# A change to a kernel

A Trainium2 kernel in raw Bass. Each change is traced through the code before it is run; then its result is given, and at the end why.

## The inputs

From the reference program:

~~~python
D_MODEL = 1024
BATCH = 1
SEQ = 512
DEPTH = 1
DEC_BATCH = 1
DEC_SEQ = 1024
PAST_LEN = 128
HEAD_DIM = 64
N_HEADS = D_MODEL // HEAD_DIM
A_HEADS = N_HEADS // 2
A_KV_HEADS = 2
A_GROUP = A_HEADS // A_KV_HEADS
A_RADIUS = 128
B_HEADS = N_HEADS - A_HEADS
B_DILATIONS = ((128, 1), (512, 4), (2048, 16))
A_WIDTH = A_HEADS * HEAD_DIM
A_KV_WIDTH = A_KV_HEADS * HEAD_DIM
B_WIDTH = B_HEADS * HEAD_DIM
MIX_WIDTH = A_WIDTH + B_WIDTH
IN_WIDTH = A_WIDTH + 2 * A_KV_WIDTH + 3 * B_WIDTH
N_EXPERTS = 16
N_GROUPS = 4
EXPERTS_PER_GROUP = N_EXPERTS // N_GROUPS
TOP_K = 2
D_EXPERT = 256
D_SHARED = 256
DEEPNORM_ALPHA = (2 * DEPTH) ** 0.25
DEEPNORM_BETA = (8 * DEPTH) ** -0.25
LN_EPS = 1e-5
RMS_EPS = 1e-6
kernel_name = "hybrid_bidir_window_dilated_moe_encoder"
_drawn_inputs = setup_inputs
def setup_inputs(seed: int = 0) -> dict:
    key = jax.random.key(seed)
    ks = jax.random.split(key, 22)
    nrm = jax.random.normal
    f32 = jnp.float32
    col_scale = jnp.concatenate([
        jnp.ones((A_WIDTH + A_KV_WIDTH,), f32),
        jnp.full((A_KV_WIDTH,), DEEPNORM_BETA, f32),
        jnp.ones((2 * B_WIDTH,), f32),
        jnp.full((B_WIDTH,), DEEPNORM_BETA, f32)])
    return {
        "x_prompt": nrm(ks[0], (BATCH, SEQ, D_MODEL), f32),
        "x_sample": nrm(ks[1], (DEC_BATCH, DEC_SEQ, D_MODEL), f32),
        "w_in": nrm(ks[2], (DEPTH, D_MODEL, IN_WIDTH), f32) * D_MODEL ** -0.5 * col_scale,
        "sink_a": nrm(ks[3], (DEPTH, A_HEADS), f32),
        "norm_a": 1.0 + 0.02 * nrm(ks[4], (DEPTH, A_WIDTH), f32),
        "norm_b": 1.0 + 0.02 * nrm(ks[5], (DEPTH, B_WIDTH), f32),
        "w_out": nrm(ks[6], (DEPTH, MIX_WIDTH, D_MODEL), f32) * MIX_WIDTH ** -0.5 * DEEPNORM_BETA,
        "ln1_g": 1.0 + 0.02 * nrm(ks[7], (DEPTH, D_MODEL), f32),
        "ln1_b": 0.02 * nrm(ks[8], (DEPTH, D_MODEL), f32),
        "w_router": nrm(ks[9], (D_MODEL, N_EXPERTS), f32) * D_MODEL ** -0.5,
        "router_bias": 0.01 * nrm(ks[10], (N_EXPERTS,), f32),
        "w_gate": nrm(ks[11], (DEPTH, N_EXPERTS, D_MODEL, D_EXPERT), f32) * D_MODEL ** -0.5,
        "w_up": nrm(ks[12], (DEPTH, N_EXPERTS, D_MODEL, D_EXPERT), f32) * D_MODEL ** -0.5,
        "w_down": nrm(ks[13], (DEPTH, N_EXPERTS, D_EXPERT, D_MODEL), f32) * D_EXPERT ** -0.5 * DEEPNORM_BETA,
        "ws_gate": nrm(ks[14], (DEPTH, D_MODEL, D_SHARED), f32) * D_MODEL ** -0.5,
        "ws_up": nrm(ks[15], (DEPTH, D_MODEL, D_SHARED), f32) * D_MODEL ** -0.5,
        "ws_down": nrm(ks[16], (DEPTH, D_SHARED, D_MODEL), f32) * D_SHARED ** -0.5 * DEEPNORM_BETA,
        "ln2_g": 1.0 + 0.02 * nrm(ks[17], (DEPTH, D_MODEL), f32),
        "ln2_b": 0.02 * nrm(ks[18], (DEPTH, D_MODEL), f32),
    }
def setup_inputs(seed=0):
    import zlib
    import numpy as np
    out = dict(_drawn_inputs(seed))
    spreads = {}
    factors = {}
    for name, (base, spread) in spreads.items():
        noise = np.random.default_rng([zlib.crc32(name.encode()), seed]).standard_normal(out[name].shape)
        drawn = base * np.exp(spread * noise) if base else spread * noise
        out[name] = __import__('jax').numpy.asarray(drawn.astype(out[name].dtype))
    for name, factor in factors.items():
        out[name] = (out[name] * factor).astype(out[name].dtype)
    return out
~~~

## The kernel

This version passes the check below. Parts that the changes do not touch are left out, as marked.

~~~python
import numpy as np
import concourse.bass as bass
from concourse import mybir
from contextlib import ExitStack
FP32 = mybir.dt.float32
FP32R = mybir.dt.float32r
I32 = mybir.dt.int32
U32 = mybir.dt.uint32
ALU = mybir.AluOpType
ACT = mybir.ActivationFunctionType
AX = mybir.AxisListType
P = 128
D = 1024
KD = D // P
SEQS = ((0, 512), (512, 1024))
TOKENS = 1536
TILES = TOKENS // P
# ... lines 18 to 20 left out
NE = 16
# ... lines 22 to 28 left out
ST = 256
EARLY = 3
LATE = TOKENS // ST - EARLY
SLOT_TILES = (2 * TOKENS + NE * (ST - 1)) // ST // 2 * 2 + 2
# ... lines 33 to 40 left out
GROUPS = 9
LAST_GROUPS = 6
# ... lines 43 to 48 stand in the diff
    slopes = np.exp2(-8.0 * h / 16).astype(np.float32)
    p = np.arange(P)[:, None]
    hd8 = np.float32(8.0)
    def table(step, ok, slope, mult=None):
        t = -slope * np.abs(step).astype(np.float32)
        if mult is not None:
# ... lines 55 to 74 left out
def encoder_layer(nc, x, w_in, sink, norm_a, norm_b, w_out, ln1_g, ln1_b, w_router, router_bias,
# ... lines 76 to 79 left out
    x1_d = nc.dram_tensor("x1_scratch", (TOKENS, D), FP32, kind="Internal").ap()
    y_d = nc.dram_tensor("y_scratch", (SLOT_TILES * ST, D), FP32, kind="Internal").ap()
    ctx = ExitStack()
    with ctx:
        def isb(name, *shape):
            return ctx.enter_context(nc.sbuf_tensor(name, list(shape), I32))
# ... lines 86 to 117 left out
        two_i = isb("two_i", P, TILES, 2)
# ... lines 119 to 124 left out
        def split_pair(stack, name, words):
            return [stack.enter_context(nc.sbuf_tensor(name + part, [P, words], FP32R))
                    for part in ("_hi", "_lo")]
        def whole(t, w):
            return t[:].rearrange("p (k c) -> p k c", c=w)
        def plain(a):
            return a.bitcast(FP32)
        RAW = 2 * D + KD * D
# ... lines 133 to 167 left out
        with ExitStack() as phase:
# ... lines 169 to 174 left out
            c_work = phase.enter_context(nc.sbuf_tensor("c_work", [P, 12288], FP32))
            take, _ = cut(c_work)
            x1s = take(2, D)
            res = take(D)
            x1T = take(KD, P)
            odt = take(2, 3 * PAIRS * 2 * OW)
            om = take(2, D)
            xr = take(2, D)
# ... lines 183 to 190 left out
            bst = take(2, 6)
            mv = take(2, 2)
# ... lines 193 to 198 stand in the diff
        hx = take(2, 512)
        raw_gu = take(KD, 2 * DE)
        raw_d = take(2, D)
        slab = take(2, D)
        base = take(TILES, D)
        with ExitStack() as phase:
            r_work = phase.enter_context(nc.sbuf_tensor("r_work", [P, 2 * GU], FP32))
# ... lines 206 to 222 left out
            ej = take(SLOT_TILES)
            rq = take(2, TILES * 2)
# ... lines 225 to 234 stand in the diff
        move(2048)
        ln2g = take(D)
        ln2b = take(D)
        zb = take(D)
        zjunk = take(D)
        ob = slab
        zsum, minus_mean, mean_32, zvar, rstd2 = (tri[:, TILES * c:TILES * c + TILES] for c in range(5))
        bank = [ctx.enter_context(nc.psum_tensor(f"bank{b}", [P, 512], FP32)) for b in range(8)]
        names = """c_loaded x_ld0 x_ld1 xt_made xts_ready
            v_made v_ready vb_st0 vb_st1 proj_made proj_hi proj_ready dup_done dup_q ta_loaded t1_loaded t2_loaded
            v1_loaded v2_loaded qk_made biased exp_done pT_made pT_ready pv_made o_ready units_begun steps_begun steps_late zeros_ready y_zeroed
            o_st0 o_st1 o_st2 wo_loaded wr_loaded
            wv_ld0 wv_ld1 wv_hi wv_made xs_hi wraw_ld wq_hi wq_lo wo_hi wo_lo
# ... lines 248 to 258 stand in the diff
        for g in range(3):
            s0, L = SEQS[g > 0]
# ... lines 261 to 305 left out
        PLAN = proj_plan([(0, 5), (6, 11), (12, 17), (18, 24), (25, 31), (33, 41), (42, 51), (52, 61), (62, 71)])
        PLAN_LAST = proj_plan([(0, 5), (6, 11), (12, 16), (17, 21), (22, 25), (27, 31)])
# ... lines 308 to 310 left out
        def splits(last):
            end = group_end(PLAN_LAST if last else PLAN)
            return {end[0] + 2: 0} if last else {end[0] + 2: 0, end[3] + 2: 1, end[5] + 2: 2}
# ... lines 314 to 324 left out
                return u, i, last
            return (u - UNITS, i + 1, False) if not last else None
# ... lines 327 to 332 stand in the diff
        def _(sp):
            x_t = x.rearrange("(t p) d -> t p d", p=P)
# ... lines 335 to 340 left out
            def wait(sem, value):
                sp.wait_ge(S[sem], value)
                sp.sem_inc(S["steps_begun"], 1)
# ... lines 344 to 387 left out
            def dup(n, what, g, slot, keys):
                wait("proj_ready", n + 1)
                cols = slice(GT * g, GT * g + GT)
                for half in range(2):
                    rows = slice(HD * half, HD * half + HD)
                    for part in range(2):
                        src = plain(stage[part][rows, :])
# ... lines 395 to 511 left out
            def load_raw_gu(gate_w, up_w):
                sp.dma_start(raw_gu[:, :, 0:DE], gate_w.rearrange("(k p) f -> p k f", p=P)).then_inc(S["wg_ld"], 16)
                sp.dma_start(raw_gu[:, :, DE:2 * DE], up_w.rearrange("(k p) f -> p k f", p=P))\
                  .then_inc(S["wg_ld"], 16)
            def load_raw_d(w):
                sp.dma_start(raw_d, w.rearrange("(k p) n -> p k n", p=P)).then_inc(S["wd_ld"], 16)
# ... lines 518 to 537 left out
                c_step(t, t % 2, lambda d, t=t: 0 <= t + d < TILES)
            x1_two = x1_d.rearrange("(q h p) d -> q p h d", h=2, p=P)
# ... lines 540 to 548 stand in the diff
            first = sp.value_load(ej_i[0:1, 0:1], min_val=0, max_val=NE - 1)
            load_raw_gu(w_gate[first], w_up[first])
            sp.wait_ge(S["table_ready"], 1)
            more = sp.value_load(more_i[0:1, 0:1], min_val=MIN_PAIRS - 2, max_val=SLOT_TILES // 2 - 2)
            def load_d(j):
                e = sp.value_load(ej_i[0:1, bass.ds(j, 1)], min_val=0, max_val=NE - 1)
                sp.wait_ge(S["wd_lo"], j * 4 + 4)
                load_raw_d(w_down[e])
            def load_gu(j):
                e = sp.value_load(ej_i[0:1, bass.ds(j, 1)], min_val=0, max_val=NE - 1)
                sp.wait_ge(S["wg_lo"], j * KD + KD)
# ... lines 560 to 563 left out
            wait("wg_lo", (more * 2 + 5) * KD)
            load_raw_gu(ws_gate, ws_up)
            def load_late(n):
                wait("xgT_made", (more * 2 + (EARLY + 4 + n)) * 2)
                if n > 0:
                    sp.wait_ge(S["base_set"], 2 * (EARLY + n))
                for h in range(2):
                    sp.dma_start(xg[:, h, :], x1_d[ST * (EARLY + n) + P * h:ST * (EARLY + n) + P * h + P, :])\
                      .then_inc(S["late_ld"], 16)
# ... lines 573 to 575 left out
            wait("wd_lo", more * 8 + 20)
# ... lines 577 to 579 left out
            wait("wg_lo", (more * 2 + 6) * KD)
            sp.dma_start(ln2g, ln2_g.partition_broadcast(P)).then_inc(S["ln2_loaded"], 16)
            sp.dma_start(ln2b, ln2_b.partition_broadcast(P)).then_inc(S["ln2_loaded"], 16)
            out_st = (S["out_st0"], S["out_st1"])
            for t in range(TILES):
                sp.wait_ge(S["fin_ready"], t + 1)
# ... lines 586 to 589 left out
        def _(pe):
            def transposes(src, banks, sem):
                for c in range(KD):
                    last = nc.tensor.transpose(banks[c // 4][:, P * (c % 4):P * (c % 4) + P],
                                               src[:, P * c:P * c + P], ident)
                last.then_inc(sem, 1)
# ... lines 596 to 637 left out
            KEYS = {0: (3, 0), 24: (4, 2), 40: (6, 2)}
            QUERIES = {0: (1, 5), 8: (2, 5), 16: (3, 5), 24: (4, 5), 40: (5, 5), 56: (6, 5)}
            def qk(u, i, last):
                kind, half, q_hi, q_lo, k, n, tab, v = kinds[u]
                if u in KEYS:
                    first, per = KEYS[u]
                    pe.wait_ge(S["dup_done"], 64 * (first + (i * 3 if u else 0)))
                if u in QUERIES:
                    first, per = QUERIES[u]
                    pe.wait_ge(S["dup_q"], 128 * (first + i * 6))
# ... lines 648 to 652 left out
            def pT(u, i, last):
# ... lines 654 to 656 left out
                for c in sorted(range(len(v)), key=lambda c: -v[c][0]):
                    r = v[c][0]
                    end = nc.tensor.transpose(bank[2 + u % 2][0:r, P * c:P * c + P],
                                              prob[:, ring(u, last), at[c]:at[c] + r], ident)
                end.then_inc(S["pT_made"], 1)
            def pv(u, i):
# ... lines 663 to 669 left out
                for c, (r, rows) in enumerate(v):
                    end = nc.tensor.matmul(o, probT[0:r, u % 2, P * c:P * c + P], rows,
                                           start=c == 0, stop=c == len(v) - 1)
                if u % 4 == 3:
                    end.then_inc(S["pv_made"], 1)
# ... lines 675 to 682 left out
            def pair(i, last):
                for g in range(UNITS):
                    for u in ahead(g, last):
                        if (at := unit_at(u, i, last)) is not None:
                            qk(*at)
                    proj_steps(g, i, last)
                    if (at := unit_at(g + 1, i, last)) is not None:
# ... lines 690 to 700 left out
            def dxt(src, half, q, n):
                if n >= LATE0:
# ... lines 703 to 710 stand in the diff
                    pe.wait_ge(S["oT_lo"], TILES)
                if n == EARLY and half == 0:
                    pe.wait_ge(S["table_ready"], 1)
                transposes(src[:, half, :], bank[5:7] if n == 0 else bank[2:4], S["xgT_made"])
            def op(t, s, first=False, between=None):
                pe.wait_ge(S["oT_lo"], t + 1)
                if first:
# ... lines 718 to 721 left out
                if between is not None:
                    order.sort(key=lambda kc: kc[1])
                for k, c in order:
                    if between is not None and (k, c) == (0, 1):
                        between()
                    a, b = s * D + k * P, k * D + 512 * c
                    last = three(bank[c][:], oT_hi[:, a:a + P], oT_lo[:, a:a + P],
                                 wo_hi[:, b:b + 512], wo_lo[:, b:b + 512], k == 0, k == KD - 1)
                last.then_inc(S["op_made"], 1)
# ... lines 731 to 748 left out
            def c_step(t, s, ok, n):
# ... lines 750 to 756 left out
                if n == TILES - 2:
                    dxt(slab, 0, 0, 0)
# ... lines 759 to 768 left out
            def dgu(q, s, n, after=None):
                pe.wait_ge(S["xg_lo"], 2 * q + 2)
# ... lines 771 to 782 stand in the diff
                                     x_hi[:, k, :], x_lo[:, k, :], k == 0, k == KD - 1)
                    if f == 3:
                        last.then_inc(S["gx_made"], 1)
                    if after is not None:
                        after(f)
            def ddn(q, s, half, n):
                if half == 0:
                    pe.wait_ge(S["h_lo"], q + 1)
                    if n == 0 or EARLY <= n <= LATE0:
                        pe.wait_ge(S["wd_lo"], 4 if n == 0 else (q - (EARLY - 2)) * 4)
                if n > 0:
                    pe.wait_ge(S["y_read0" if half == 0 else "y_read1"], q)
                else:
                    pe.wait_ge(S["lg_ready"], TILES)
                for k in range(2):
                    for c in range(2):
                        a, b = s * 512 + k * 256 + half * P, k * D + 512 * c
                        last = three(bank[4 + 2 * half + c][:], h_hi[:, a:a + P], h_lo[:, a:a + P],
                                     wd_hi[:, b:b + 512], wd_lo[:, b:b + 512], k == 0, k == 1)
# ... lines 802 to 816 stand in the diff
                    ddn(q - 1, 1 - s, 0, n - 1)
                if not last:
                    dxt(src, 1, q + 1, n + 1)
                if down:
                    ddn(q - 1, 1 - s, 1, n - 1)
            pe.wait_ge(S["xg_lo"], 2)
            x1t(TILES - 2, 0, banks=bank[5:7])
# ... lines 824 to 827 left out
            pe.wait_ge(S["xg_lo"], 2 * EARLY)
# ... lines 829 to 835 left out
                                        start=False, stop=t == TILES - 1)
# ... lines 837 to 849 stand in the diff
            dxt(xg, 1, EARLY, EARLY)
# ... lines 851 to 857 left out
            for n in range(LATE):
                d_step(more * 2 + (EARLY + 4 + n), (n + 1) % 2, LATE0 + n)
            end = more * 2 + (EARLY + 4 + LATE - 1)
            for half in range(2):
                ddn(end, LATE % 2, half, LATE0 + LATE - 1)
        @block.scalar
        def _(act):
            def copy(o, i):
                return nc.scalar.activation(o, i, ACT.Copy)
            def two_banks(dst, banks, sem):
                copy(dst[:, 0:4, :], banks[0][:].rearrange("p (k c) -> p k c", c=P))
                copy(dst[:, 4:8, :], banks[1][:].rearrange("p (k c) -> p k c", c=P)).then_inc(sem, 1)
            vb_st = (S["vb_st0"], S["vb_st1"])
            for n, c in (("vb_st0", 16), ("vb_st1", 16), ("o_st0", 16), ("o_st1", 16), ("o_st2", 16),
                         ("y_st0", 16), ("y_st1", 16)):
                act.sem_inc(S[n], c)
# ... lines 874 to 916 left out
            STAGE_FREE = [("dup_q", 2), ("dup_q", 3), ("dup_done", 5), ("dup_q", 4), ("dup_done", 6),
                          ("dup_q", 5), ("dup_q", 6), ("dup_done", 7)]
            def stage_free(n, i):
                what, first = STAGE_FREE[n]
                if what == "dup_q":
                    act.wait_ge(S["dup_q"], 128 * (i * 6 + first))
                else:
                    act.wait_ge(S["dup_done"], 64 * (i * 3 + first))
# ... lines 925 to 941 left out
            def pair(i, last):
                end = group_end(PLAN_LAST if last else PLAN)
# ... lines 944 to 994 left out
            def high(dst, at, step, banks, sem):
                view = dst[:].rearrange("p (k c) -> p k c", c=step)[:, at // step:at // step + KD,
                                                                  at % step:at % step + P]
                copy(view[:, 0:4, :], banks[0][:].rearrange("p (k c) -> p k c", c=P))
                copy(view[:, 4:8, :], banks[1][:].rearrange("p (k c) -> p k c", c=P)).then_inc(sem, 1)
            def oT_high(t, s):
                act.wait_ge(S["oT_made"], t + 1)
                high(oT_hi, s * D, P, bank[5:7], S["oT_hi"])
# ... lines 1003 to 1005 left out
            def x1t(t, banks=bank[2:4]):
                act.wait_ge(S["x1T_made"], t + 1)
                two_banks(x1T, banks, S["x1T_ready"])
# ... lines 1009 to 1017 stand in the diff
                    norm(2, 0)
# ... lines 1019 to 1024 left out
                if ok(-3):
                    x1t(t - 3)
# ... lines 1027 to 1033 stand in the diff
                nc.scalar.activation(w[0][:, bass.ds(k * 512, 512)], raw_gu.rearrange("p k f -> p (k f)")
                                     [:, bass.ds(k * 512, 512)], ACT.Copy).then_inc(S["wg_hi"], 1)
# ... lines 1036 to 1045 left out
            act.wait_ge(S["wg_ld"], 32)
# ... lines 1047 to 1057 left out
            def gu_split(q, s, n):
                act.wait_ge(S["wg_ld"], (q - (EARLY - 2)) * 32)
# ... lines 1060 to 1062 left out
                act.wait_ge(S["gx_made"], q - 1)
                for k in range(KD):
                    gu_high(0, k, w_gu[gu_slot(s, n)])
            def dn_split(q, n):
                if n == 0:
                    act.wait_ge(S["wd_ld"], 16)
                    act.wait_ge(S["op_made"], TILES)
                else:
                    act.wait_ge(S["wd_ld"], (q - (EARLY - 2)) * 16)
                    act.wait_ge(S["dx_made"], 2 * q)
                flat = raw_d.rearrange("p k n -> p (k n)")
                for c in range(4):
                    copy(wd_hi[:, 512 * c:512 * c + 512], flat[:, 512 * c:512 * c + 512]).then_inc(S["wd_hi"], 1)
            def y_rows(q, half):
                act.wait_ge(S["dx_made"], 2 * q + half + 1)
                if half == 0:
                    act.wait_ge(S["gcol_ready"], q - (EARLY - 1))
                act.wait_ge(S["y_st0" if half == 0 else "y_st1"], (q - (EARLY - 1)) * 16)
                for c in range(2):
                    last = nc.scalar.activation(slab[:, half, 512 * c:512 * c + 512], bank[4 + 2 * half + c][:],
                                                ACT.Copy, scale=gcol[:, half:half + 1])
                last.then_inc(S["y_read0" if half == 0 else "y_read1"], 1)
                act.wait_ge(S["y_read0" if half == 0 else "y_read1"], q + 1)
                act.dma_start(y_t[2 * q + (half - 2 * EARLY)], slab[:, half, :])\
                   .then_inc(S["y_st0" if half == 0 else "y_st1"], 16)
            def base_set(tile, rows):
                for h in range(2):
                    nc.scalar.activation(base[:, 2 * tile + h, :], rows[:, h, :], ACT.Copy, scale=ALPHA)\
# ... lines 1091 to 1098 stand in the diff
                    gu_split(q + 1, 1 - s, n + 1)
                if n == 0:
                    dn_split(0, 0)
                    lg(TILES - 2)
                    x1t(TILES - 1, banks=bank[5:7])
# ... lines 1104 to 1115 stand in the diff
                    nc.scalar.activation(score.rearrange("p t e -> p (t e)"), logits.rearrange("p t e -> p (t e)"),
                                         ACT.Exp, scale=-1.0).then_inc(S["lgexp_done"], 1)
                if last:
                    act.wait_ge(S["wg_lo"], (q - (EARLY - 2)) * KD - (LATE - 1) * KD)
                    act.sem_inc(S["steps_late"], 1)
                    for t in range(2):
# ... lines 1122 to 1142 stand in the diff
                nc.scalar.activation(mean_32[:, c], zsum[:, c], ACT.Copy, scale=-1.0 / D / 32)
# ... lines 1144 to 1150 stand in the diff
            x1t(TILES - 2, banks=bank[5:7])
            store_x1(TILES - 1, 1)
# ... lines 1153 to 1159 left out
            for n in range(LATE):
                d_step(more * 2 + (EARLY + 4 + n), (n + 1) % 2, LATE0 + n)
# ... lines 1162 to 1164 left out
        def _(dve):
# ... lines 1166 to 1171 left out
            def xt(t):
                dve.wait_ge(S["xs_hi"], t + 1)
                for c in range(2):
                    hi, lo = (whole(w, TOKENS)[:, 4 * c:4 * c + 4, t * P:t * P + P] for w in (xT_hi, xT_lo))
# ... lines 1176 to 1202 left out
            def bias(u, i, last):
# ... lines 1204 to 1210 left out
                dve.sem_inc(S["units_begun"], 1)
# ... lines 1212 to 1231 left out
            def pair(i, last):
                end = group_end(PLAN_LAST if last else PLAN)
# ... lines 1234 to 1263 left out
            def low(dst, hi, at, step, banks, sem):
                dv, hv = (a[:].rearrange("p (k c) -> p k c", c=step)[:, at // step:at // step + KD,
                                                                   at % step:at % step + P]
                          for a in (dst, hi))
                for c in range(2):
                    last = V.tensor_tensor(dv[:, 4 * c:4 * c + 4, :],
                                           banks[c][:].rearrange("p (k c) -> p k c", c=P),
                                           plain(hv[:, 4 * c:4 * c + 4, :]), ALU.subtract)
                last.then_inc(sem, 1)
# ... lines 1273 to 1275 left out
            def residual(t, s, n):
                dve.drain()
                dve.wait_ge(S["op_made"], t + 1)
# ... lines 1279 to 1309 left out
            def merge_factors(t, s):
# ... lines 1311 to 1313 left out
                V.tensor_tensor(mR[:, 0, :], mL[:, 0, :], mD[:, 3, :], ALU.add)
                V.tensor_tensor(mR[:, 1, :], mL[:, 1, :], mL[:, 2, :], ALU.add)
# ... lines 1316 to 1321 left out
            def merge_rows(t, s):
# ... lines 1323 to 1326 left out
                                mW[:, 2, :].unsqueeze(2).to_broadcast([P, 8, HD]), ALU.mult)
                V.tensor_tensor(om[:, s, 0:512].rearrange("p (h e) -> p h e", e=HD), heads(s)[:, 0, :, 0:HD],
# ... lines 1329 to 1337 stand in the diff
                if ok(2):
                    merge_max(t + 2, s, m * 16 + 32)
# ... lines 1340 to 1342 left out
                    merge_factors(t + 2, s)
                    merge_rows(t + 2, s)
# ... lines 1345 to 1351 stand in the diff
            bias(0, 0, False)
            bias(1, 0, False)
# ... lines 1354 to 1365 left out
            def gu_split(q, s, n):
                flat = raw_gu.rearrange("p k f -> p (k f)")
                w_hi, w_lo = w_gu[gu_slot(s, n)]
                for k in range(KD):
                    w = slice(512 * k, 512 * k + 512)
                    dve.wait_ge(S["wg_hi"], (q - (EARLY - 1)) * KD + (k + 1))
                    V.tensor_tensor(w_lo[:, w], flat[:, w], plain(w_hi[:, w]), ALU.subtract)\
                     .then_inc(S["wg_lo"], 1)
            def dn_split(q, n):
                flat = raw_d.rearrange("p k n -> p (k n)")
                for c in range(4):
                    w = slice(512 * c, 512 * c + 512)
                    dve.wait_ge(S["wd_hi"], c + 1 if n == 0 else (q - (EARLY - 1)) * 4 + (c + 1))
                    V.tensor_tensor(wd_lo[:, w], flat[:, w], plain(wd_hi[:, w]), ALU.subtract)\
                     .then_inc(S["wd_lo"], 1)
# ... lines 1381 to 1386 stand in the diff
                last.then_inc(S["y_read0" if half == 0 else "y_read1"], 1)
            def gated(q, s):
                dve.wait_ge(S["sg_ready"], q + 1)
                V.tensor_tensor(hx[:, s, :], sg[:, s, :], bank[1][:], ALU.mult).then_inc(S["hx_made"], 1)
            def h_low(q, s):
# ... lines 1392 to 1417 stand in the diff
                n = val.shape[1] * val.shape[2] // 4
                v4, c4, r4_ = (a.rearrange("p t e -> p (t e)").rearrange("p (n f) -> p n f", f=4)
                               for a in (val, tmp, rk))
                V.tensor_copy(r4_, start.unsqueeze(1).to_broadcast([P, n, 4]))
                for d in range(1, 4):
# ... lines 1423 to 1425 left out
                    V.tensor_tensor(r4_[:, :, d:4], r4_[:, :, d:4], c4[:, :, 0:4 - d], ALU.add)
# ... lines 1427 to 1431 left out
            def route_scores():
                V.memset(msk[:, TILES, :], 0.0)
                dve.wait_ge(S["lgexp_done"], 1)
                V.tensor_scalar(flat(score), flat(score), 1.0, None, ALU.add)
# ... lines 1436 to 1516 left out
            def route_done():
                dve.wait_ge(S["idm_made"], 1)
                V.tensor_copy(gtab, bank[2][:, COLS:2 * COLS])
                V.tensor_copy(idtab[:], bank[2][:, 0:COLS]).then_inc(S["table_ready"], 1)
            out_st = (S["out_st0"], S["out_st1"])
            def z_out(t, s):
                if t == 0:
                    dve.wait_ge(S["ln2_loaded"], 32)
                dve.wait_ge(S["z_rstd"], t + 1)
                if t > 1:
                    dve.wait_ge(out_st[s], t // 2 * 16)
                dve.drain()
                V.scalar_tensor_tensor(zb, base[:, t, :], minus_mean[:, t:t + 1], ln2g, ALU.add, ALU.mult)
# ... lines 1530 to 1550 stand in the diff
            add_shared(0, 0, 1)
# ... lines 1552 to 1562 stand in the diff
            with dve.Fori(0, more) as i:
                d_step(2 * i + (EARLY + 3), 0, EARLY + 3)
                d_step(2 * i + (EARLY + 4), 1, EARLY + 4)
# ... lines 1566 to 1578 stand in the diff
            G = nc.gpsimd
            def rsqrt(dst, src, eps):
                G.tensor_tensor(dst, src, eps.to_broadcast([P, dst.shape[1]]), ALU.add)
                pool.drain()
                return G.tensor_tensor(dst, dst, minus_half.to_broadcast([P, dst.shape[1]]), ALU.pow)
            def c_step(t, s, ok, k=None):
# ... lines 1585 to 1590 left out
                if k is not None:
                    pool.wait_ge(S["wg_hi"], k + 1)
                    w = bass.ds(k * 512, 512)
                    G.tensor_tensor(gu1[1][:, w], raw_gu.rearrange("p k f -> p (k f)")[:, w],
                                    plain(gu1[0][:, w]), ALU.subtract).then_inc(S["wg_lo"], 1)
# ... lines 1596 to 1603 left out
            for h in range(2):
# ... lines 1605 to 1610 stand in the diff
                for h in range(2):
                    G.indirect_dma_start(out=xg[:, h, :], out_offset=None, in_=x1_d,
                                         in_offset=bass.IndirectOffsetOnAxis(ap=idc[:, h:h + 1].bitcast(U32),
                                                                             axis=0)).then_inc(S["g_ld"], 16)
            def weights(q):
# ... lines 1616 to 1622 stand in the diff
                gather(i + (EARLY + 2), None)
            end = more * 2 + (EARLY + 3)
            weights(end - 1)
            weights(end)
# ... lines 1627 to 1655 stand in the diff
def kernel(**inputs):
# ... lines 1657 to 1670 left out
    args.append(nc.dram_tensor("out_y", (TOKENS, D), FP32, kind="ExternalOutput").ap())
# ... lines 1672 to 1675 left out
~~~

## The check

Each version is built for the chip and then run in the instruction-level simulator with its race detector on. The run must end, and the outputs must be finite and agree with the reference within bounds. A version can fail by a data race, a semaphore race, a deadlock, NaN or inf, wrong values, a read of memory that it has not written, or a refusal by the build. The simulator fills memory that was never written with NaN and refuses most reads of bytes that still belong to an earlier tile.

## Change 1, to the kernel above

~~~diff
--- before.py
+++ after.py
@@ -43,6 +43,7 @@
 WO_UNIT = 44
 ZERO_PARTS = 16
 MERGE_UNIT = 62
+ROWS = 4
 BIG = 3.0e38
 def constants():
     h = np.arange(1, 17, dtype=np.float32)
@@ -193,6 +194,9 @@
             rstd = take(2, 1)
             oT_hi, oT_lo = split_pair(phase, "oT", 2 * D)
         GU = KD * 2 * DE
+        with ExitStack() as phase:
+            phase.enter_context(nc.sbuf_tensor("xg2_space", [P, RAW + 8 * D], FP32))
+            xg2 = split_pair(phase, "xgT2", KD * 2 * P)
         d_work = ctx.enter_context(nc.sbuf_tensor("d_work", [P, RAW + TILES * D], FP32))
         take, _ = cut(d_work)
         sg = take(2, 512)
@@ -225,10 +229,14 @@
             oneB = take(2 * TILES, 2, COLS)
             oneA = take(2 * TILES, P)
         gu0 = split_pair(ctx, "w_gu0", GU)
-        xg_hi, xg_lo = split_pair(ctx, "xgT", KD * 2 * P)
+        xg1 = split_pair(ctx, "xgT", KD * 2 * P)
         wd_hi, wd_lo = split_pair(ctx, "w_dn", 2 * D)
         h_hi, h_lo = split_pair(ctx, "hT", 2 * 512)
         xg = ctx.enter_context(nc.sbuf_tensor("xg", [P, 2, D], FP32))
+        with ExitStack() as phase:
+            xg3 = split_pair(phase, "xgT3", KD * 2 * P)
+            rbuf_t = phase.enter_context(nc.sbuf_tensor("rbuf", [P, ROWS * D], FP32))
+            rbuf = rbuf_t[:].rearrange("p (b d) -> p b d", d=D)
         gu1 = split_pair(ctx, "w_gu1", GU)
         w_gu = (gu0, gu1)
         take, move = cut(d_work)
@@ -248,11 +256,11 @@
             od_ld0 od_ld1 xr_ld0 xr_ld1 x1_st0 x1_st1 op_made res_done oT_made oT_hi oT_lo om_ready
             merge_need merge_exp merged squares rms_rstd ln_var ln_rstd x1_ready x1T_made x1T_ready
             lg_made lg_ready lgexp_done
-            rows_ld base_set wg_ld wd_ld wg_hi wg_lo wd_hi wd_lo xgT_made xg_hi xg_lo gx_made sg_ready
+            rows_ld rows1_ld base_set wg_ld wd_ld wg_hi wg_lo wd_hi wd_lo xgT_made xg_hi xg_lo gx_made sg_ready
             hx_made h_hi h_lo dx_made y_read0 y_read1 y_st0 y_st1
             cum_need cum_made cum_read ej_ready id_need idm_made table_ready ids_col gathers_begun g_ld late_ld
-            gcol_ready ln2_loaded z_var z_eps z_rstd fin_ready out_st0 out_st1""".split()
-        names += [f"e_add{t}" for t in range(TILES)]
+            gcol_ready ln2_loaded z_added z_var z_eps z_rstd fin_ready out_st0 out_st1""".split()
+        names += [f"e_add{t}" for t in range(TILES)] + [f"r_ld{b}" for b in range(ROWS)]
         S = {n: ctx.enter_context(nc.semaphore(n)) for n in names}
         block = ctx.enter_context(nc.Block())
         kinds = []
@@ -327,6 +335,8 @@
         LATE0 = EARLY + 6
         def gu_slot(s, n):
             return 1 if n < EARLY else 0 if n >= LATE0 else 1 - s
+        def xg_of(n):
+            return xg2 if n in (1, EARLY + 1) else xg3 if n == LATE0 + 1 else xg1
         FIRST_BANK = [7, 6, 7, 6, 7, 6]
         PROJ_BANK = [7, 6, 7, 6, 7, 7, 6, 7, 6]
         @block.sync
@@ -540,9 +550,12 @@
             for q in range(EARLY):
                 for h in range(2):
                     sp.wait_ge(S[f"x1_st{h}"], 16 * (q + 1))
-                if q > 0:
-                    sp.wait_ge(S["base_set"], 2 * q)
-                    sp.wait_ge(S["xgT_made"], 2 * q)
+                if q == 1:
+                    sp.dma_start(xg[:], x1_two[q]).then_inc(S["rows1_ld"], 16)
+                    continue
+                if q > 1:
+                    sp.wait_ge(S["base_set"], 2)
+                    sp.wait_ge(S["xgT_made"], 2)
                 sp.dma_start(slab, x1_two[q]).then_inc(S["rows_ld"], 16)
             sp.wait_ge(S["ej_ready"], 1)
             sp.wait_ge(S["wg_lo"], KD)
@@ -703,8 +716,14 @@
                     pe.wait_ge(S["late_ld"], 32 * (n - LATE0 + 1))
                 elif n >= EARLY:
                     pe.wait_ge(S["g_ld"], (q - (EARLY - 1)) * 32)
+                elif n == 1:
+                    pe.wait_ge(S["rows1_ld"], 16)
                 else:
-                    pe.wait_ge(S["rows_ld"], 16 * (q + 1))
+                    pe.wait_ge(S["rows_ld"], 16 * (n // 2 + 1))
+                if n == EARLY and half:
+                    pe.wait_ge(S["hx_made"], EARLY)
+                    transposes(src[:, half, :], bank[0:2], S["xgT_made"])
+                    return
                 if n > 0 or half:
                     pe.wait_ge(S["xg_lo"], 2 * q + half)
                 else:
@@ -771,12 +790,14 @@
                 if n == 0 or EARLY <= n <= LATE0:
                     pe.wait_ge(S["wg_lo"], KD if n == 0 else (q - (EARLY - 2)) * KD)
                 if n > 0:
-                    pe.wait_ge(S["hx_made"], q)
+                    pe.wait_ge(S["sg_ready"], q)
                 else:
                     pe.wait_ge(S["res_done"], TILES)
                 w_hi, w_lo = (whole(w, 2 * DE) for w in w_gu[gu_slot(s, n)])
-                x_hi, x_lo = whole(xg_hi, 2 * P), whole(xg_lo, 2 * P)
+                x_hi, x_lo = (whole(w, 2 * P) for w in xg_of(n))
                 for f in range(4):
+                    if f == 2 and n > 0:
+                        pe.wait_ge(S["hx_made"], q)
                     o = bank[f // 2][:, 256 * (f % 2):256 * (f % 2) + 256]
                     for k in range(KD):
                         last = three(o, w_hi[:, k, P * f:P * f + P], w_lo[:, k, P * f:P * f + P],
@@ -802,15 +823,29 @@
                 last.then_inc(S["dx_made"], 1)
             def d_step(q, s, n):
                 last = n == LATE0 + LATE - 1
-                src = slab if n + 1 < EARLY else xg
+                src = slab if n + 1 < EARLY and n + 1 != 1 else xg
                 down = n > 0 and n != EARLY
-                def logits_first(f):
+                def first(f):
                     if f == 0:
                         rt(TILES - 2)
                         x1t(TILES - 1, 1, banks=bank[5:7])
+                    if f == 1:
+                        dxt(src, 0, q + 1, n + 1)
                     if f == 2:
                         rt(TILES - 1)
-                dgu(q, s, n, logits_first if n == 0 else None)
+                        dxt(src, 1, q + 1, n + 1)
+                def first_routed(f):
+                    if f in (1, 2):
+                        dxt(src, f - 1, q + 1, n + 1)
+                def first_late(f):
+                    if f == 1:
+                        for half in range(2):
+                            ddn(q - 1, 1 - s, half, n - 1)
+                            dxt(src, half, q + 1, n + 1)
+                among = {0: first, EARLY: first_routed, LATE0: first_late}.get(n)
+                dgu(q, s, n, among)
+                if among is not None:
+                    return
                 if not last:
                     dxt(src, 0, q + 1, n + 1)
                 if down:
@@ -837,13 +872,13 @@
             last.then_inc(S["cum_made"], 1)
             dgu(2, 0, 2)
             ddn(1, 1, 0, 1)
-            ddn(1, 1, 1, 1)
             pe.wait_ge(S["id_need"], 1)
             for c in range(2 * TILES):
                 last = nc.tensor.matmul(bank[2][:, 0:2 * COLS], oneA[:, c, :],
                                         oneB[:, c].rearrange("p a b -> p (a b)"),
                                         start=c == 0, stop=c == 2 * TILES - 1)
             last.then_inc(S["idm_made"], 1)
+            ddn(1, 1, 1, 1)
             ddn(2, 0, 0, 2)
             ddn(2, 0, 1, 2)
             dxt(xg, 0, EARLY, EARLY)
@@ -1009,9 +1044,9 @@
             def store_x1(t, s):
                 act.wait_ge(S["x1_ready"], t + 1)
                 act.dma_start(x1_t[t], x1s[:, s, :]).then_inc(S["x1_st1" if s else "x1_st0"], 16)
-            def xg_high(q, half, banks=bank[2:4]):
+            def xg_high(q, half, n, banks=bank[2:4]):
                 act.wait_ge(S["xgT_made"], 2 * q + half + 1)
-                high(xg_hi, half * P, 2 * P, banks, S["xg_hi"])
+                high(xg_of(n)[0], half * P, 2 * P, banks, S["xg_hi"])
             def c_step(t, s, ok, n=4):
                 if n == 0:
                     merge_exp(2)
@@ -1027,7 +1062,7 @@
                 if ok(2) and n > 0:
                     norm(t + 2, s)
                 if n == TILES - 1:
-                    xg_high(0, 0, bank[5:7])
+                    xg_high(0, 0, 0, bank[5:7])
                 if ok(-1) and ok(0):
                     store_x1(t - 1, 1 - s)
             def gu_high(n_k, k, w):
@@ -1091,8 +1126,12 @@
                       .then_inc(S["base_set"], 1)
             def d_step(q, s, n):
                 last = n == LATE0 + LATE - 1
-                if EARLY <= n - 2 < LATE0:
+                soon = n in (0, EARLY, LATE0)
+                if EARLY <= n - 2 < LATE0 - 1:
                     y_rows(q - 2, 1)
+                if n == LATE0:
+                    act.wait_ge(S["late_ld"], 32)
+                    base_set(EARLY, xg)
                 if EARLY <= n - 1 <= LATE0:
                     dn_split(q - 1, n - 1)
                 if EARLY < n + 1 <= LATE0:
@@ -1104,12 +1143,23 @@
                 if n == 1:
                     for h in range(2):
                         act.wait_ge(S[f"x1_st{h}"], 16 * (TILES // 2))
-                if n < EARLY:
-                    act.wait_ge(S["rows_ld"], 16 * (q + 1))
+                if n == 1:
+                    act.wait_ge(S["rows1_ld"], 16)
+                    base_set(n, xg)
+                elif n < EARLY:
+                    act.wait_ge(S["rows_ld"], 16 * (n // 2 + 1))
                     base_set(n, slab)
-                if n >= LATE0:
+                if n > LATE0:
                     act.wait_ge(S["late_ld"], 32 * (n - LATE0 + 1))
                     base_set(EARLY + n - LATE0, xg)
+                if n == LATE0:
+                    y_rows(q - 1, 0)
+                if soon:
+                    xg_high(q + 1, 0, n + 1)
+                if n == LATE0:
+                    y_rows(q - 1, 1)
+                if soon:
+                    xg_high(q + 1, 1, n + 1)
                 if n == 0:
                     lg(TILES - 1)
                     act.wait_ge(S["lg_ready"], TILES)
@@ -1122,21 +1172,21 @@
                         z_stats(t)
                 act.wait_ge(S["gx_made"], q + 1)
                 nc.scalar.activation(sg[:, s, :], bank[0][:], ACT.Silu).then_inc(S["sg_ready"], 1)
-                if not last and n != EARLY - 1:
-                    xg_high(q + 1, 0)
+                if not last and not soon and n != EARLY - 1:
+                    xg_high(q + 1, 0, n + 1)
                 act.wait_ge(S["hx_made"], q + 1)
                 copy(h_hi[:, s * 512:s * 512 + 512], hx[:, s, :]).then_inc(S["h_hi"], 1)
                 if n == EARLY - 1:
                     gu_split(q + 1, 1 - s, n + 1)
-                    xg_high(q + 1, 0)
-                if not last:
-                    xg_high(q + 1, 1)
-                if EARLY <= n - 1 < LATE0:
+                    xg_high(q + 1, 0, n + 1)
+                    xg_high(q + 1, 1, n + 1, bank[0:2])
+                elif not last and not soon:
+                    xg_high(q + 1, 1, n + 1)
+                if EARLY <= n - 1 < LATE0 - 1:
                     y_rows(q - 1, 0)
             def z_stats(t):
                 c = slice(t, t + 1)
-                act.wait_ge(S[f"e_add{t}"], 32)
-                act.drain()
+                act.wait_ge(S["z_added"], t + 1)
                 nc.scalar.activation(zjunk, base[:, t, :], ACT.Copy, accum_out=zsum[:, c])
                 act.drain()
                 nc.scalar.activation(minus_mean[:, c], zsum[:, c], ACT.Copy, scale=-1.0 / D)
@@ -1144,7 +1194,7 @@
                 act.drain()
                 nc.scalar.activation(zjunk, base[:, t, :], ACT.Square, scale=1.0 / 32,
                                      bias=mean_32[:, c], accum_out=zvar[:, c]).then_inc(S["z_var"], 1)
-            xg_high(0, 1, bank[5:7])
+            xg_high(0, 1, 0, bank[5:7])
             lg(TILES - 4)
             x1t(TILES - 3)
             lg(TILES - 3)
@@ -1329,9 +1379,10 @@
                                 mW[:, 0, :].unsqueeze(2).to_broadcast([P, 8, HD]), ALU.mult)
                 dve.drain()
                 V.tensor_tensor(om[:, s, 512:1024], om[:, s, 512:1024], junk2, ALU.add).then_inc(S["merged"], 1)
-            def xg_low(q, half, banks=bank[2:4]):
+            def xg_low(q, half, n, banks=bank[2:4]):
                 dve.wait_ge(S["xg_hi"], 2 * q + half + 1)
-                low(xg_lo, xg_hi, half * P, 2 * P, banks, S["xg_lo"])
+                hi, lo = xg_of(n)
+                low(lo, hi, half * P, 2 * P, banks, S["xg_lo"])
             def c_step(t, s, m, ok, n=4):
                 if ok(-1):
                     residual(t - 1, 1 - s, (m + s) * 16)
@@ -1345,7 +1396,7 @@
                 if ok(1) and n == 0:
                     oT_low(t + 1, 1 - s)
                 if n == TILES - 1:
-                    xg_low(0, 0, bank[5:7])
+                    xg_low(0, 0, 0, bank[5:7])
                 if ok(-1):
                     ln1_stats(t - 1, 1 - s)
                     ln1_apply(t - 1, 1 - s, None if isinstance(t, int) and t < 3 else (m + s - 1) * 16)
@@ -1381,6 +1432,8 @@
             def add_shared(q, tile, half):
                 dve.wait_ge(S["dx_made"], 2 * q + half + 1)
                 dve.wait_ge(S["base_set"], 2 * tile + half + 1)
+                if tile >= EARLY:
+                    dve.wait_ge(S[f"e_add{2 * tile + half}"], 16)
                 for c in range(2):
                     b = base[:, 2 * tile + half, 512 * c:512 * c + 512]
                     last = V.tensor_tensor(b, b, bank[4 + 2 * half + c][:], ALU.add)
@@ -1392,26 +1445,37 @@
                 dve.wait_ge(S["h_hi"], q + 1)
                 V.tensor_tensor(h_lo[:, s * 512:s * 512 + 512], hx[:, s, :],
                                 plain(h_hi[:, s * 512:s * 512 + 512]), ALU.subtract).then_inc(S["h_lo"], 1)
+            def add_rows(t):
+                dve.wait_ge(S[f"r_ld{t % ROWS}"], 16 * (t // ROWS) + 16)
+                dve.wait_ge(S[f"e_add{t}"], 16)
+                dve.drain()
+                V.tensor_tensor(base[:, t, :], base[:, t, :], rbuf[:, t % ROWS, :], ALU.add).then_inc(S["z_added"], 1)
             def d_step(q, s, n):
                 last = n == LATE0 + LATE - 1
+                soon = n in (0, EARLY, LATE0)
                 if n > LATE0 + 1:
                     add_shared(q - 2, EARLY + n - 2 - LATE0, 1)
                 if EARLY <= n - 1 <= LATE0:
                     dn_split(q - 1, n - 1)
                 if EARLY < n + 1 <= LATE0:
                     gu_split(q + 1, 1 - s, n + 1)
+                if n == LATE0 + 1:
+                    add_rows(0)
+                    add_rows(1)
                 if last:
+                    add_rows(2)
                     z_out(0, 0)
+                    add_rows(3)
                     z_out(1, 1)
+                if soon:
+                    xg_low(q + 1, 0, n + 1)
+                    xg_low(q + 1, 1, n + 1)
                 gated(q, s)
-                if not last:
-                    xg_low(q + 1, 0)
+                if not last and not soon:
+                    xg_low(q + 1, 0, n + 1)
                 h_low(q, s)
-                if not last:
-                    xg_low(q + 1, 1)
-                if n == EARLY:
-                    add_shared(q - 1, n - 1, 0)
-                    add_shared(q - 1, n - 1, 1)
+                if not last and not soon:
+                    xg_low(q + 1, 1, n + 1)
                 if n > LATE0:
                     add_shared(q - 1, EARLY + n - 1 - LATE0, 0)
             def ranks(val, tmp, rk, start):
@@ -1530,21 +1594,21 @@
                 dve.drain()
                 V.scalar_tensor_tensor(ob[:, s, :], zb, rstd2[:, t:t + 1], ln2b, ALU.mult, ALU.add)\
                  .then_inc(S["fin_ready"], 1)
-            xg_low(0, 1, bank[5:7])
+            xg_low(0, 1, 0, bank[5:7])
             residual(TILES - 1, 1, 16 * (TILES // 2))
             ln1_stats(TILES - 1, 1)
             ln1_apply(TILES - 1, 1, 16 * (TILES // 2 - 1))
             dn_split(0, 0)
+            xg_low(1, 0, 1)
+            xg_low(1, 1, 1)
             gated(0, 0)
-            xg_low(1, 0)
             h_low(0, 0)
-            xg_low(1, 1)
             route_scores()
             route_groups()
             gated(1, 1)
-            xg_low(2, 0)
+            xg_low(2, 0, 2)
             h_low(1, 1)
-            xg_low(2, 1)
+            xg_low(2, 1, 2)
             add_shared(0, 0, 0)
             route_slots()
             route_tables()
@@ -1552,11 +1616,13 @@
             gated(2, 0)
             h_low(2, 0)
             add_shared(1, 1, 0)
+            route_done()
             add_shared(1, 1, 1)
-            route_done()
             gu_split(EARLY, 1, EARLY)
-            xg_low(EARLY, 0)
-            xg_low(EARLY, 1)
+            add_shared(2, 2, 0)
+            add_shared(2, 2, 1)
+            xg_low(EARLY, 0, EARLY)
+            xg_low(EARLY, 1, EARLY, bank[0:2])
             for q in range(EARLY, EARLY + 3):
                 d_step(q, q % 2, q)
             more = dve.value_load(more_i[0:1, 0:1], min_val=MIN_PAIRS - 2, max_val=SLOT_TILES // 2 - 2)
@@ -1566,13 +1632,16 @@
             d_step(more * 2 + (EARLY + 3), 0, EARLY + 5)
             for n in range(LATE):
                 d_step(more * 2 + (EARLY + 4 + n), (n + 1) % 2, LATE0 + n)
-            z_out(2, 0)
-            z_out(3, 1)
             end = more * 2 + (EARLY + 4 + LATE - 1)
             add_shared(end - 1, EARLY + LATE - 2, 1)
+            for t in range(2, 4):
+                add_rows(t + 2)
+                z_out(t, t % 2)
             for half in range(2):
                 add_shared(end, EARLY + LATE - 1, half)
             for t in range(4, TILES):
+                if t + 2 < TILES:
+                    add_rows(t + 2)
                 z_out(t, t % 2)
         @block.gpsimd
         def _(pool):
@@ -1605,6 +1674,8 @@
                 pool.wait_ge(S[f"x1_st{h}"], 16 * (TILES // 2))
             def gather(q, s):
                 pool.wait_ge(S["xgT_made"], q * 2)
+                if s == 0:
+                    pool.wait_ge(S["base_set"], 4)
                 G.tensor_copy(idc[:], idtab[:, bass.ds((q - EARLY) * 2, 2)]).then_inc(S["ids_col"], 1)
                 pool.wait_ge(S["ids_col"], q - (EARLY - 1))
                 pool.sem_inc(S["gathers_begun"], 1)
@@ -1616,7 +1687,7 @@
                 pool.wait_ge(S["y_read1"], q)
                 G.tensor_copy(gcol, gtab[:, bass.ds((q - EARLY) * 2, 2)]).then_inc(S["gcol_ready"], 1)
             gather(EARLY, 0)
-            gather(EARLY + 1, 1)
+            gather(EARLY + 1, None)
             more = pool.value_load(more_i[0:1, 0:1], min_val=MIN_PAIRS - 2, max_val=SLOT_TILES // 2 - 2)
             with pool.Fori(0, more * 2 + 2) as i:
                 weights(i + EARLY)
@@ -1627,29 +1698,40 @@
             for half in range(2):
                 pool.wait_ge(S["y_st0" if half == 0 else "y_st1"], more * 32 + 80)
                 pool.sem_inc(S["gathers_begun"], 1)
-            def add_rows(t, c):
-                if c:
-                    pool.wait_ge(S[f"e_add{t}"], 16)
-                elif t >= 2 * EARLY:
-                    pool.wait_ge(S["y_read0" if t % 2 == 0 else "y_read1"], end + (t // 2 - EARLY + 2))
-                    pool.sem_inc(S["gathers_begun"], 1)
+            def first_rows(t):
+                if t >= 2 * EARLY:
+                    pool.wait_ge(S["base_set"], t + 1)
                 G.indirect_dma_start(out=base[:, t, :], out_offset=None, in_=y_d,
-                                     in_offset=bass.IndirectOffsetOnAxis(ap=two_i[:, t, c:c + 1].bitcast(U32),
-                                                                         axis=0),
+                                     in_offset=bass.IndirectOffsetOnAxis(ap=two_i[:, t, 0:1].bitcast(U32), axis=0),
                                      compute_op=ALU.add).then_inc(S[f"e_add{t}"], 16)
+            def second_rows(t):
+                if t >= ROWS:
+                    pool.wait_ge(S["z_added"], t - ROWS + 1)
+                G.indirect_dma_start(out=rbuf[:, t % ROWS, :], out_offset=None, in_=y_d,
+                                     in_offset=bass.IndirectOffsetOnAxis(ap=two_i[:, t, 1:2].bitcast(U32), axis=0))\
+                 .then_inc(S[f"r_ld{t % ROWS}"], 16)
             def z_rsqrt(t, s):
                 pool.wait_ge(S["z_var"], t + 1)
                 G.tensor_tensor(rstd2[:, t:t + 1], zvar[:, t:t + 1], eps_ln, ALU.add).then_inc(S["z_eps"], 1)
                 pool.wait_ge(S["z_eps"], t + 1)
                 G.tensor_tensor(rstd2[:, t:t + 1], rstd2[:, t:t + 1], minus_half, ALU.pow).then_inc(S["z_rstd"], 1)
-            LAG = 2
-            for t in range(TILES + 2 * LAG):
+            for t in (6, 7):
+                first_rows(t)
+            for t in range(3):
+                first_rows(t)
+                second_rows(t)
+            for t in (8, 9):
+                first_rows(t)
+            for t in range(3, 2 * EARLY):
+                first_rows(t)
+                second_rows(t)
+                z_rsqrt(t - 3, t % 2)
+            for t in (10, 11):
+                first_rows(t)
+            for t in range(2 * EARLY, TILES + 3):
                 if t < TILES:
-                    add_rows(t, 0)
-                if LAG <= t < TILES + LAG:
-                    add_rows(t - LAG, 1)
-                if t >= 2 * LAG:
-                    z_rsqrt(t - 2 * LAG, t % 2)
+                    second_rows(t)
+                z_rsqrt(t - 3, t % 2)
 _WEIGHTS = ["w_in", "sink_a", "norm_a", "norm_b", "w_out", "ln1_g", "ln1_b", "w_router", "router_bias",
             "w_gate", "w_up", "w_down", "ws_gate", "ws_up", "ws_down", "ln2_g", "ln2_b"]
 _WHOLE = {"w_router", "router_bias"}
~~~

### Trace

1. Hunks in order.
   - `ROWS = 4`.
   - `xg2`, placed behind `xg2_space` of RAW + 8·D words.
   - `xgT` renamed `xg1`; `xg3` and `rbuf` placed before `gu1`.
   - Semaphores `rows1_ld`, `z_added`, `r_ld0..3`.
   - `xg_of(n)`.
   - SP loads the rows of q=1 into `xg` instead of `slab`.
   - `dxt` gets new waits, and banks 0/1 for n=EARLY half 1.
   - `dgu` waits `sg_ready`, then `hx_made` at f=2.
   - PE `d_step` interleaves; `ddn(1,1,1,1)` moves behind the id matmuls.
   - ACT: `xg_high` takes n, and `base_set` and `y_rows` move; `z_stats` waits `z_added`.
   - DVE: `add_rows` is added; `add_shared` and `xg_low` are reordered.
   - Pool: gather waits `base_set`; `first_rows`/`second_rows` replace `add_rows`.

2. Space, in units of D = 1024 words. RAW = 2 + 8 = 10. `d_work` = 22, from 0 to 22. Its takes are sg 1, hx 1, raw_gu 4, raw_d 2, slab 2, so `base` starts at 10. `gu0` is 2·4096 words = 8, at 22..30. `xg1` is 30..34, `w_dn` 34..38, `hT` 38..40, `xg` 40..42, `gu1` 42..50. `xg2_space` is 18, so `xg2` is 18..22, which is base tiles 8..11. `xg3` + `rbuf` = 4 + 4 = 8, all of `gu1`. The top of the stack does not grow.

3. Is `xg3`/`rbuf` written while `gu1` is read? The last user of `gu1` is `dgu` at n=LATE0-1. `xg3` is written after `xgT_made`, from a transpose PE issues after that `dgu`; MATMULs complete in program order. `rbuf` is filled after `y_st` reaches more·32+80, which follows `ddn` of that step. Closed.

4. Is `xg2` safe against base? It is used for n=1 and n=EARLY+1. Tiles 8..11 are set by `base_set` for n ≥ LATE0+1, after `dgu` of EARLY+1. Closed.

5. Banks 0/1 for the transpose at n=EARLY half 1: PE waits `hx_made >= 3`, posted by `gated(2, 0)`, which reads bank 1 after `sg_ready` 3 covers bank 0. The next `dgu(3)` waits `xg_lo >= 8`, after both readers. Closed.

6. Deadlock around `ddn(1,1,1,1)`? PE waits `id_need`, then runs the id matmuls, then the `ddn`. DVE runs `route_tables` before `gated(2,0)`, then `add_shared(1,1,0)`, `route_done`, `add_shared(1,1,1)`. The orders agree. `ddn(2,0,0,2)` needs `y_read0 >= 2`, given by the half-0 adds of q=0 and 1. No cycle.

7. `rows_ld` counts: q=0 gives 16 and q=2 gives 32; `n // 2 + 1` asks 16 and 32. The reload waits `base_set >= 2` and `xgT_made >= 2`, so both readers of `slab` are done. Closed.

8. The new write to `xg` at q=1: who owned 40..42 before? The c phase must coexist with `raw_gu` and `slab` (within 2..10) and with `gu1` (42..50), since Pool's `c_step` already writes `gu1[1]` from `raw_gu`, and `dxt(slab, 0, 0, 0)` runs at c_step TILES-2. So above `slab` it has 10..42, or 32 D. Its contents are `c_work` 12, the `oT` pair 4, and `wo_hi`/`wo_lo` with index k·D + 512·c up to 8 D each, 16. The sum is 32, exactly full. A persistent `wo` would give 50 + 16 = 66 D, or 264 KiB, over the 208 KiB usable that the Trainium skill's SBUF page states. The lines that allocate `wo` are left out, but this arithmetic leaves no free place for it. `oT` is taken after `c_work`, so with `wo` ahead of `c_work`, `oT_hi` is 38..40 and `oT_lo` 40..42.

9. Does that layout agree with the old waits? `hT` at 38..40 is first written after `op` is over. `wd_hi` at 34..36 lies on the tail of om and on xr, and `dn_split(0)` waits `op_made` TILES. `xg1` at 30..34 lies over odt and the head of om, dead by c_step 11. It agrees. Old `xg` was first written by the gather, behind `xgT_made` and `table_ready`, long after `op(11)`.

10. What orders the new DMA? On SP, for q=1: `sp.wait_ge(S[f"x1_st{h}"], 16 * (q + 1))`, so 32 on each, meaning tiles 0..3 are stored. The next line is `sp.dma_start(xg[:], x1_two[q])`. The removed path waited `base_set >= 2` and `xgT_made >= 2`; `base_set(0, slab)` stands on ACT behind `dn_split(0, 0)`, which waits `op_made >= TILES`. That wait went with the removed lines.

11. Could unseen SP lines put the loop behind `op(11)`? The q=0 load stands ahead of q=1. PE needs `rows_ld >= 16` inside c_step 10 for `dxt(slab, 0, 0, 0)`, while DVE's `residual(t - 1, ...)` places `op(11)` in c_step 11. An SP wait for `op(11)` before q=0 would therefore hang the passing version. Between q=0 and q=1 only the printed waits stand. So nothing puts the load behind the reads of `oT_lo` by `three(... oT_hi, oT_lo ...)` for tile 11. Its slot 1 covers the upper D of `oT_lo`, which is `xg[:, 1, :]`.

12. Do the consumers help? PE and ACT wait `rows1_ld` before reading `xg`, which orders their reads after the load but not the load after `op`. The x1 stores of tiles 2 and 3 descend from `op` of those tiles only. The suspicion stands.

13. The tail, briefly. `add_rows(t)` waits `r_ld` 16, or 32 and 48 on later rounds, and `e_add`. `second_rows(t)` for t ≥ 4 waits `z_added >= t-3`. `first_rows` for tiles 6..11 waits `base_set >= t+1`; `add_shared` on those tiles waits `e_add`. `z_rsqrt(0)` needs `add_rows(0)`, whose two DMAs are already issued. No cycle appears.

14. Weighing: every newly placed buffer closes except the early load into `xg`. The space count puts that buffer on `oT_lo`, live until tile 11, and the wait that held the q=1 load back is gone. The race detector should report the DMA write against PE's reads or DVE's writes of `oT_lo`, ahead of any value comparison. The doubt is the unprinted allocation order of `wo`. The forecast is a data race.

Verdict before the run: it fails with a data race (chance of passing: 17 in 100).

### Result

The version failed with a data race.

~~~text
RaceCondition: Single-core race (core 0)
WRITE(xg) without proper synchronization with prior op READ(oT_lo) which is PE instruction #4102, but this WRITE is only synchronized with PE instructions through #4072. The current op is SDMA packets on HWDGE queue of SP (qSPDynamicHW) engines 0,1,2,3,4,5,6,7,8,9,10,11,12,13,14,15 (#447 on engine 0).
Prior Instruction I-4062 :  PE Matmult out=[dt.float32@bank1_set:[[512, 128], [1, 512]]] in=[dt.float32r@w_o_hi_set+512:[[8192, 128], [1, 512]], dt.float32r@oT_lo_set:[[2048, 128], [1, 128]]] start_tensor_calc=False stop_tensor_calc=False tile_size=(128, 128) tile_position=(0, 0) 
Current Instruction I-718 :  SP DMACopy wait:S[x1_st1]>=32 out=[dt.float32@xg_set:[[2048, 128], [1024, 2], [1, 1024]]] in=[dt.float32@x1_scratch_set+262144:[[1024, 128], [131072, 2], [1, 1024]]] queue=qSPDynamicHW mode=Copy oob_is_err=True cce_op=AluOpType.bypass single_packet=False ant_dge_precooked=True  update:S[rows1_ld]+=16
~~~

## Trying a fix

Steps 10 and 11 found it: SP instruction I-718 writes `xg` after only `x1_st1` >= 32, while PE #4102 still reads `oT_lo`. A repair must put that load behind `op_made` >= `TILES`; the other new buffers are written behind later PE work.

~~~diff
--- before.py
+++ after.py
@@ -552,4 +552,5 @@
                     sp.wait_ge(S[f"x1_st{h}"], 16 * (q + 1))
                 if q == 1:
+                    sp.wait_ge(S["op_made"], TILES)
                     sp.dma_start(xg[:], x1_two[q]).then_inc(S["rows1_ld"], 16)
                     continue
~~~

Each `op` posts `op_made` once after its last matmul, so 12 covers every read of `oT_lo`, and the DVE writes that PE waited for. No deadlock should follow: the q=0 load is already issued, and `rows1_ld` is first needed in `dgu` of n=0, behind all twelve `op` calls. The remaining risk is a second fault in the reordered later steps or the row sums, which the run had not reached. Chance of passing: 77 in 100.

The patched version failed with a data race.

~~~text
RaceCondition: Single-core race (core 0)
WRITE(d_work) without proper synchronization with prior op WRITE(d_work) which is Activation instruction #1100, but this WRITE is only synchronized with Activation instructions through #1099.
Prior Instruction I-7782 : ACT Activation out=[dt.float32@d_work_set+5120:[[22528, 128], [1, 1024]], dt.float32@keep_set+164:[[1088, 128], [1, 1]]] in=[dt.float32@d_work_set+10240:[[22528, 128], [1, 1024]], dt.float32@keep_set+152:[[1088, 128], [1, 1]], 0.03125, 0] func=ActivationFunctionType.Square  update:S[z_var]++1
Current Instruction I-7784 : ACT Activation wait:S[z_added]>=2 out=[dt.float32@d_work_set+5120:[[22528, 128], [1, 1024]], dt.float32@keep_set+129:[[1088, 128], [1, 1]]] in=[dt.float32@d_work_set+11264:[[22528, 128], [1, 1024]], 0, 1, 0] func=ActivationFunctionType.Copy 
~~~

### A second try, on top of the first

The first fault is gone: the `xg` write no longer appears, and another race that it hid now shows. Both instructions are ACT's and write `zjunk`, 1024 words at `d_work` offset 5120. I-7782, ACT #1100, is the `Square` of `z_stats(0)`: its input at 10240 is base tile 0. I-7784, the `Copy` of `z_stats(1)`, reads 11264, base tile 1. It is synchronized only through #1099. Its wait, `z_added` >= 2, follows DVE's `add_rows(1)`, which does not depend on that `Square`. The two inner `act.drain()` lines order steps within one call; the change removed the one after the opening wait, which ordered one call behind the last. A repair must supply that order again. The drain at the head of `z_stats` does so for every tile; the printed `add_rows` keeps its own `dve.drain()`.

~~~diff
--- before.py
+++ after.py
@@ -1189,4 +1189,5 @@
                 c = slice(t, t + 1)
                 act.wait_ge(S["z_added"], t + 1)
+                act.drain()
                 nc.scalar.activation(zjunk, base[:, t, :], ACT.Copy, accum_out=zsum[:, c])
                 act.drain()
~~~

The drain stands between the `Square` of one call and the `Copy` of the next, so both writes of `zjunk` are ordered for all twelve tiles. It waits only for ACT's own earlier work, so it adds no cycle, semaphore or space. The previous run reached the last step without complaint about the routed part. What is left to fail is the tail: later rounds of `rbuf` and the `z_added` counts, which agree when recounted, and the comparison of values. Chance of passing: 82 in 100.

The patched version passed the check.

The run confirms the wait and the drain for the simulator's schedule and data; the patched version was not run on a chip. The patch cures both races, and the drain was tried only with the first hunk in place. Given up is the overlap of the q=1 load with the end of the c phase. "after only `x1_st1` >= 32" is false: the loop also waits for `x1_st0` at 32.

## Why change 1 failed

The deciding rule, for a DMA write against another engine's accesses, is one owner of the bytes at a time unless a wait or an explicit drain orders them; it comes from the code's aliasing and the message. Before the change the q = 1 load went to `slab`, and `xg` was first written by the gather, whose printed wait is `pool.wait_ge(S["xgT_made"], q * 2)`, 6 for the first one. Each `op` also waited for `oT_lo` to be written, so `op_made` at `TILES` ends the writes as well as the reads.

The second fault has its own rule: off PE, whose matmuls complete in program order, a later compute write by the same engine to the same bytes needs an order that a wait on another engine's count does not give, unless that count itself comes after the earlier write. Before the change the `act.drain()` at the head of `z_stats` gave it.

The Trainium skill's overview calls unsynchronised access to one memory a real hazard, so a chip is harmed by the first fault: rows of x1 can replace matmul operands, and later `oT_lo` writes can replace the rows loaded. In the second, the printed lines only write `zjunk` and read it nowhere, so as far as they show, the drain changes no result and only satisfies the check.

The trace in hindsight. Steps 8 and 10 decided the first fault: `oT_lo` at the place of `xg`, and waits of only 32. The report confirms the overlap that step 8 inferred from left-out allocations.

Step 11 looked only at tile 11 in slot 1. The reported read is slot 0, so likely an even tile and thus one before tile 11. Its claim that `op(11)` sits in c_step 11 rests on left-out PE lines.

Step 9's split of odt, om and xr needs `PAIRS` and `OW`, which are not printed. Step 4 closed `xg2` against base only and never asked which c-phase buffer held 18..22; PE's `res_done` wait of TILES, ahead of the transposes for n = 1, orders that.

The second fault was there to be read in the diff. Step 1 lists that `z_stats` waits `z_added`, and step 13 follows the counts of the tail, but neither mentions that the first `act.drain()` went too. The race on `zjunk` showed only once the first was mended; with both mended, the patched version passed.

To carry over. When a load is redirected to a buffer that overlaps an earlier phase's tensor, work out whose bytes it covers and check that what the issuing engine waits for, directly or through other engines, comes after the last use of that tensor. Waits on the data being loaded do not give that order unless that data was itself produced after that last use. When a drain is removed beside a changed wait, check what it ordered on its own engine, scratch outputs included.
